# A change to a kernel

A Trainium2 kernel in raw Bass. Each change is traced through the code before it is run; then its result is given, and at the end why.

## The inputs

From the reference program:

~~~python
D_MODEL = 1024
BATCH = 1
SEQ = 512
DEPTH = 2
HEAD_DIM = 64
ROT_DIM = HEAD_DIM // 4
ROPE_THETA = 500000.0
NORM_EPS = 1e-6
Q_BLOCK = 128
D_FF = 2816
SB_HEADS = 4
NSA_HEADS = 8
NSA_GROUPS = 2
NSA_HPG = NSA_HEADS // NSA_GROUPS
NSA_CMP_LEN = 32
NSA_CMP_STRIDE = 16
NSA_CMP_HIDDEN = 2 * HEAD_DIM
NSA_SEL_LEN = 64
NSA_SEL_N = 16
NSA_WINDOW = 512
NSA_FORCED_SCORE = 1.0e4
DSA_HEADS = 4
DSA_IDX_HEADS = 8
DSA_IDX_DIM = 32
DSA_IDX_ROT = DSA_IDX_DIM // 4
DSA_TOPK = 256
SB_W = SB_HEADS * HEAD_DIM
NSA_QW = NSA_HEADS * HEAD_DIM
NSA_KVW = NSA_GROUPS * HEAD_DIM
DSA_QW = DSA_HEADS * HEAD_DIM
IN_WIDTHS = (SB_W, SB_W, SB_W,
             NSA_QW, NSA_KVW, NSA_KVW, NSA_KVW, NSA_KVW, NSA_KVW, NSA_KVW, 3 * NSA_HEADS,
             DSA_QW, HEAD_DIM, HEAD_DIM, DSA_IDX_HEADS * DSA_IDX_DIM, DSA_IDX_DIM, DSA_IDX_HEADS)
D_IN = sum(IN_WIDTHS)
DEPTH_2 = 1
HEADS_PER_GROUP = 8
DILATED_GROUPS = ((128, 1), (512, 4), (2048, 16))
N_GROUPS = len(DILATED_GROUPS)
def setup_inputs(seed=0):
    out = dict(first_inputs(seed))
    for name, value in second_inputs(seed + 1).items():
        if name != "x":
            out[name + "_2"] = value
    return out
def setup_inputs(seed=0):
    import zlib
    import numpy as np
    out = dict(_drawn_inputs(seed))
    spreads = {}
    factors = {'ffn1_norm': 2.922,
     'nsa_q_norm': 8.0,
     'nsa_k_norm': 8.0,
     'dsa_q_norm': 8.0,
     'dsa_k_norm': 8.0,
     'ffn2_norm': 4.012,
     'b_glu_2': 24.033,
     'b_conv_ln_2': 24.805,
     'rel_bias_table_2': 8.0,
     'g_pre_mix_2': 8.0,
     'b_dw_2': 31.689,
     'g_conv_ln_2': 8.0,
     'b_conv_out_2': 37.349,
     'g_post_mix_2': 8.0,
     'g_pre_ffn_2': 7.27,
     'g_post_ffn_2': 8.0}
    for name, (base, spread) in spreads.items():
        noise = np.random.default_rng([zlib.crc32(name.encode()), seed]).standard_normal(out[name].shape)
        drawn = base * np.exp(spread * noise) if base else spread * noise
        out[name] = jnp.asarray(drawn.astype(out[name].dtype))
    for name, factor in factors.items():
        out[name] = (out[name] * factor).astype(out[name].dtype)
    return out
~~~

## The kernel

This version passes the check below. Parts that the changes do not touch are left out, as marked.

~~~python
import math
import itertools
from contextlib import ExitStack
import numpy as np
import concourse.bass as bass
from concourse import mybir
P = 128
F32 = mybir.dt.float32
F32R = mybir.dt.float32r
ALU = mybir.AluOpType
ACT = mybir.ActivationFunctionType
AX = mybir.AxisListType
D, S, L = 1024, 512, 2
KD = D // P
TB = S // P
# ... lines 16 to 25 left out
HD, G, SB_H = 64, 2, 4
# ... lines 27 to 31 left out
NG, NH2, CW = 3, 8, 31
CU = S + CW - 1
# ... lines 34 to 41 left out
        self.nc, self.at, self.most = nc, start, start
    def tensor(self, name, cols, dtype=F32):
        t = self.nc.alloc_sbuf_tensor_at(name, [P, cols], dtype, offset=self.at)
        assert self.at + cols * 4 <= 229368, (name, self.at)
        self.at += -(-cols * 4 // 32) * 32
        return t
def program(nc, A, out, layers=L, dumps=()):
# ... lines 49 to 73 left out
    ident, ones = cst[:, 0:P], cst[:, P:2 * P]
# ... lines 75 to 88 left out
    o_hi = part3.tensor("o_hi", KD * S, F32R)
    o_lo = part3.tensor("o_lo", KD * S, F32R)
# ... lines 91 to 105 left out
    before = Place(nc, o_t_at)
# ... lines 107 to 115 left out
    def xc_made(q, part, g):
        rows = slice(64 * g, 64 * g + 64)
# ... lines 118 to 121 left out
        at = STRIDE * (q % 2) + 2 * i + 1
# ... lines 123 to 142 left out
    neg_m, den, coef = tables.tensor("neg_m", 80), idle.tensor("den", 80), part2.tensor("coef", 80)
# ... lines 144 to 160 left out
    def w2(kv):
        return gn[:, 1280 + kv * HD:1280 + (kv + 1) * HD]
# ... lines 163 to 173 left out
    y = nc.alloc_sbuf_tensor_at("y", [P, KD * S], F32, offset=h_hi_at)
    b2 = nc.alloc_sbuf_tensor_at("block2_columns", [P, B2_COLS], F32, offset=SBUF_END - B2_COLS * 4)
    start = Place(nc, arena)
    bias_tab = start.tensor("bias_table", NG * NH2)
# ... lines 178 to 184 stand in the diff
    m_hi2 = merge.tensor("m_hi2", KD * S, F32R)
    c_hi_at = merge.at
    c_hi = merge.tensor("c_hi", KD * S, F32R)
    c_lo = merge.tensor("c_lo", KD * S, F32R)
    o_lo2 = nc.alloc_sbuf_tensor_at("o_lo2", [P, 4 * S], F32R, offset=merge.at)
    sig2 = [merge.tensor(f"sig2_{i}", 2 * S) for i in range(3)]
# ... lines 191 to 210 stand in the diff
    bias_once = nc.dram_tensor("bias_once", (NG * NH2, BW), F32, kind="Internal").ap()
    bias_dram = nc.dram_tensor("bias_rows", (NG * NH2, P * BW), F32, kind="Internal").ap()
    def bc(name, i):
        return b2[:, B2[name][0] + i:B2[name][0] + i + 1]
# ... lines 215 to 221 stand in the diff
    raw_full = [sem(f"raw_full{s}") for s in range(SLOTS)]
    unit_hi, unit_lo, unit_used = sem("unit_hi_done"), sem("unit_lo_done"), sem("unit_used")
    arrived, released = sem("arrived"), sem("released")
    passed = sem("passed")
# ... lines 226 to 230 left out
    for n in ("gains_in bias_tab_in bias_mm bias_out_a bias_out_v glu qk_out o_out conv job_parts mean centred c_norm c_val c_hi c_lo ya_out x_post y_norm block_made sig_kept "
              "sq_summed stat_sum stat_std stat_rs stat_diag rstd h_f32 h_hi h_lo "
              "dve_step x_val x_hi x_lo pad sb_hi sb_lo sb_out v_out t_out turned roped small_out hid cmp_mm cmp_keys cmp_turned mixer_in zn head_sum head_std gates vcb_zero x_sent x_back gate_z ab_scaled sig_in0 sig_in1 "
              "job_red job_sc job_exp job_tr job_pv pt_out ring_in ring_out o_part gate up sig_ab rs_out xc_in split_hi split_lo coef cmp_scaled sb_z sb_sp sb_c sb_w sb_o sb_d sb_zm sb_abs sb_e sb_ln idx_acc "
              "cmp_exp cmp_sub merged_o o_hi o_lo o_tr sig branches part_sum m_val m_hi m_lo "
# ... lines 236 to 252 left out
    def split_hi(act, r, u):
# ... lines 254 to 256 left out
        nc.scalar.activation(w_hi[u % SLOTS][:], raw[u % SLOTS][:], ACT.Copy).then_inc(unit_hi, 1)
    def split_lo(dve, r, u):
        dve.wait_ge(unit_hi, SLOTS * r + u + 1)
        nc.vector.tensor_tensor(w_lo[u % SLOTS][:], raw[u % SLOTS][:], w_hi[u % SLOTS][:].bitcast(F32),
                                ALU.subtract).then_inc(unit_lo, 1)
    MIX1_UNITS, MIX1_EMPTY = 28, (26, 27)
    def first_gate_hi(act, r):
# ... lines 264 to 268 left out
        nc.scalar.activation(w_hi[u % SLOTS][:], raw[u % SLOTS][:], ACT.Copy).then_inc(unit_hi, 1 + len(MIX1_EMPTY))
    def first_gate_lo(dve, r):
        u = MIX1_UNITS
        dve.wait_ge(unit_hi, SLOTS * r + u + 1)
        nc.vector.tensor_tensor(w_lo[u % SLOTS][:], raw[u % SLOTS][:], w_hi[u % SLOTS][:].bitcast(F32),
                                ALU.subtract).then_inc(unit_lo, 1 + len(MIX1_EMPTY))
# ... lines 275 to 278 left out
    def unit_product(pe, r, u, dst, hi, lo, k0=0, n=8, first=True, last=True, late=None, each=None):
        pe.wait_ge(unit_lo, SLOTS * r + u + 1)
        for k in range(n):
            w = slice(k * P, (k + 1) * P)
# ... lines 283 to 290 left out
    def unit_part(pe, r, u, dst, first, end, arrive=False):
        if first == 0:
            pe.wait_ge(unit_lo, SLOTS * r + u + 1)
        for k in range(first, end):
            w = slice(k * P, (k + 1) * P)
# ... lines 296 to 312 left out
    def tile_sum_pe(pe, k, no, dst, done, squares=None):
        pe.wait_ge(s["sq"], no)
        for b in range(TB):
            of = sq[k % 2][:] if squares is None else squares[k]
            mm = nc.tensor.matmul(dst[:, b:b + 1], of[:, b * P:(b + 1) * P], inv_d, start=(k == 0 and b == 0), stop=(k == KD - 1),
                                  skip_group_check=True)
# ... lines 319 to 325 left out
    def stats_act(act, use, eps, sums=None):
        act.wait_ge(s["stat_sum"], use + 1)
        nc.scalar.activation(tiny[:, 0:TB], bank[7][:, 0:TB] if sums is None else sums[:, 0:TB], ACT.Sqrt, bias=eps).then_inc(s["stat_std"], 1)
    def stats_dve(dve, use):
        dve.wait_ge(s["stat_std"], use + 1)
        nc.vector.reciprocal(tiny[:, 4:4 + TB], tiny[:, 0:TB]).then_inc(s["stat_rs"], 1)
        dve.wait_ge(s["stat_rs"], use + 1)
        for b in range(TB):
            nc.vector.tensor_scalar(diag[:, b * P:(b + 1) * P], ident, tiny[:, 4 + b:5 + b], None,
                                    ALU.mult).then_inc(s["stat_diag"], 1)
        dve.wait_ge(s["rstd"], use + 1)
    def scaled_hi(act, xk, hk, gain):
        nc.scalar.activation(hk, xk, ACT.Copy, scale=gain).then_inc(s["h_hi"], 1)
    def scaled_lo(dve, xk, hk, lk, gain, no):
        dve.wait_ge(s["h_hi"], no)
        nc.vector.scalar_tensor_tensor(out=lk, in0=xk, scalar=gain, in1=hk.bitcast(F32), op0=ALU.mult,
                                       op1=ALU.subtract).then_inc(s["h_lo"], 1)
# ... lines 343 to 392 left out
    def ffn_act(act, f, r, g=None, last=False):
        fence(act, f)
        stats_act(act, 0, eps_col[:, 0:1])
        with act.Fori(0, FT // 2) as i:
            for t in range(2):
# ... lines 398 to 402 left out
                nc.scalar.activation(act_hi[:, bass.ds(2 * i * S + t * S, S)], val[t][:], ACT.Copy).then_inc(s["act_hi"], 1)
# ... lines 404 to 419 left out
    def ffn_dve(dve, f, r, g=None, last=False):
# ... lines 421 to 427 left out
        with dve.Fori(0, FT // 2) as i:
            for t in range(2):
                for gu in range(2):
                    split_lo(dve, r + i, 2 * t + gu + AHEAD)
                    if gu == 0:
                        dve.wait_ge(unit_used, SLOTS * (r + i) + 2 * t + 1 + 1)
                        dve.wait_ge(s["prod"], 2 * i + t + 1)
                        nc.vector.tensor_tensor(silu[t][:], bank[t][:], rs_ffn[:], ALU.mult).then_inc(s["gate"], 1)
# ... lines 436 to 438 left out
                nc.vector.tensor_tensor(val[t][:], silu[t][:], bank[2 + t][:], ALU.mult).then_inc(s["up"], 1)
                dve.wait_ge(s["up"], 2 * i + t + 1)
                nc.vector.tensor_tensor(val[t][:], val[t][:], rs_ffn[:], ALU.mult).then_inc(s["prod"], 1)
                dve.wait_ge(s["act_hi"], 2 * i + t + 1)
                a = bass.ds(2 * i * S + t * S, S)
                nc.vector.tensor_tensor(act_lo[:, a], val[t][:], act_hi[:, a].bitcast(F32),
                                        ALU.subtract).then_inc(s["act_lo"], 1)
# ... lines 446 to 472 left out
    def sum_squares(pool, use=0):
# ... lines 474 to 523 left out
    def mix1_pe(pe, f, r):
        unit_product(pe, r, 0, bank[0][:], h_hi, h_lo, each=s["h_lo"])
        unit_part(pe, r, 1, bank[1], 0, SPREAD_AT, arrive=True)
# ... lines 527 to 535 left out
        for u in (6, 7, 8, 9, 10, 11, 12, 13, 14, 15, 16, 18, 20, 22, 24, 25):
# ... lines 537 to 547 left out
            if u == 20:
                pe.wait_ge(s["hid"], 2)
                for g in range(G):
                    mm = nc.tensor.matmul(bank[KV_BANKS[0]][0:NC, 128 + g * HD:128 + (g + 1) * HD], hid[g][:, 0:NC], w2(0), start=True, stop=True,
                                          skip_group_check=True)
                mm.then_inc(s["cmp_keys"], 1)
            if u == 24:
                pe.wait_ge(s["hid"], 4)
                for g in range(G):
                    mm = nc.tensor.matmul(bank[KV_BANKS[1]][:, 128 + g * HD:128 + (g + 1) * HD], hid[2 + g][:, 0:P], w2(1), start=True, stop=True,
                                          skip_group_check=True)
                mm.then_inc(s["cmp_mm"], 1)
        pe.wait_ge(s["roped"], 13)
        nc.tensor.transpose(bank[KV_BANKS[0]][:, 0:NC], kcn[0:NC, 0:P], ident[0:NC, 0:NC]).then_inc(s["cmp_turned"], 1)
# ... lines 562 to 574 left out
    def mix1_act(act, f, r, l):
# ... lines 576 to 587 left out
        for u in range(MIX1_UNITS):
# ... lines 589 to 637 left out
            for c in range(3):
                for b, at in enumerate((10, 10, 11, 11) if c < 2 else (10, 10, 10, 10)):
                    if u == at + 4 * c:
                        n = norm_heads[c]
                        act.wait_ge(s["head_sum"], 4 * c + b + 1)
                        nc.scalar.activation(hstd[:, b * 8:b * 8 + n], hss[:, b * 8:b * 8 + n], ACT.Sqrt,
                                             bias=eps_col[:, 0:1], scale=1.0 / HD).then_inc(s["head_std"], 1)
# ... lines 645 to 658 left out
            if u == 24:
                act.wait_ge(s["head_sum"], 13)
                nc.scalar.activation(hstd[0:NC, 0:2], hss[0:NC, 0:2], ACT.Sqrt, bias=eps_col[0:NC, 0:1],
                                     scale=1.0 / HD).then_inc(s["head_std"], 1)
# ... lines 663 to 785 left out
        at, n = SB_CHUNKS[i]
# ... lines 787 to 804 left out
    def tile_of(q):
        n, kb = divmod(q - 5, 4)
# ... lines 807 to 825 left out
        b, at = divmod(q, JOBS)
        uses = [("turn", *tile_of(q))] if tile_of(q) else []
# ... lines 828 to 850 left out
    gate_pieces, gate_end, at = {}, {0: -1}, 24 + GATE_FIRST
# ... lines 852 to 883 left out
    def mix2_pe(pe, f, r):
# ... lines 885 to 903 left out
        def turn(n, kb):
            pe.wait_ge(s["job_exp"], 4 * n + 4)
            dst = ring(("turn", n, kb))
            for c in range(4):
                mm = nc.tensor.transpose(dst[:, c * P:(c + 1) * P], prob[n % 2][:, c * S + kb * P:c * S + (kb + 1) * P], ident)
            mm.then_inc(s["ring_in"], 1)
        def values(n, kb):
# ... lines 911 to 917 left out
            for h in range(2):
                rows = slice(64 * h, 64 * h + 64)
                if bt < 4:
                    v0 = kb * 512 + SB_H * HD + (bt // 2) * P + h * HD
# ... lines 922 to 1027 left out
    def mix2_act(act, f, r, l):
# ... lines 1029 to 1060 left out
        for q in range(SLOT_END + 1):
            b, at = divmod(q, JOBS)
            if 1 <= q <= SLOTS2:
# ... lines 1064 to 1068 left out
                nc.scalar.activation(prob[n % 2][:, c * S:c * S + w], neg_s[(q - 1) % 2][:, 0:w], ACT.Exp, scale=-1.0,
                                     bias=neg_m[:, m:m + 1], accum_out=den[:, m:m + 1]).then_inc(s["job_exp"], 1)
# ... lines 1071 to 1074 left out
                src = arrives(("turn", *tile_of(q)))
# ... lines 1076 to 1084 left out
            if b < TB and at == CMP_SCORES:
                for g in range(G):
                    src = arrives(("compressed", b, g))
                    if g == 0 and b > 0:
                        act.wait_ge(s["ring_in"], ring_no["turned", b - 1, 0] + 1)
                    nc.scalar.activation(cmp_s[:, g * P:(g + 1) * P], src[:, 0:P], ACT.Copy).then_inc(s["ring_out"], 1)
            if b < TB and at == CMP_TURN:
                src = arrives(("turned", b, 0))
                if b > 0:
                    act.wait_ge(s["ring_in"], ring_no["compressed out", b - 1, 0] + 1)
                nc.scalar.activation(cmp_t[:], src[:, 0:256], ACT.Copy).then_inc(s["ring_out"], 1)
                stick_high(b)
            if b < TB and at == CMP_OUT:
                src = arrives(("compressed out", b, 0))
                nc.scalar.activation(block_of(2, 4, b), src[:].rearrange("p (i t) -> p i t", i=4), ACT.Copy).then_inc(s["ring_out"], 1)
            if spread(q):
                g, w = group_no(*spread(q)), 512 if spread(q)[1] < 2 else 256
                src = arrives(("spread", *spread(q)))
                if g >= 2:
                    act.wait_ge(s["o_out"], g - 1)
                nc.scalar.activation(spread_c[g % 2][:, 0:w], src[:, 0:w], ACT.Copy).then_inc(s["ring_out"], 1)
            if b < TB and at == CMP_EXP:
                act.wait_ge(s["cmp_sub"], b + 1)
                nc.scalar.activation(cmp_p[:], cmp_s[:], ACT.Exp).then_inc(s["cmp_exp"], 1)
# ... lines 1109 to 1112 left out
    def mix2_pool(pool, f, l):
        fence(pool, f)
        pool.dma_start(gates_kept[0], gate_z[:]).then_inc(gate_sent, 16)
        for q in range(SLOT_END + 1):
# ... lines 1117 to 1119 left out
            if merged(q) and merged(q)[1] < 2:
                b, k = merged(q)
                g = 2 * b + k
                pool.wait_ge(s["ring_out"], ring_no["compressed out", b, 0] + 1)
# ... lines 1124 to 1128 left out
    def mix2_dve(dve, f, r):
        fence(dve, f)
        steps = [0]
        def link(ins):
            steps[0] += 1
            ins.then_inc(s["dve_step"], 1)
            dve.wait_ge(s["dve_step"], steps[0])
# ... lines 1136 to 1138 left out
        def stick(h, slot):
# ... lines 1140 to 1160 left out
            if slot in SUM_READ:
# ... lines 1162 to 1164 left out
                nc.vector.tensor_tensor(sb_z[:, at:at + n], sb_z[:, at:at + n], bank[6][:, 0:n], ALU.subtract).then_inc(s["sb_d"], 1)
        def index_sum(b, h):
            m, n = 8 * (b - 1) + h, (b + 1) * P
            dve.wait_ge(s["ring_out"], ring_no["index", b, h] + 1)
# ... lines 1169 to 1171 left out
            nc.vector.scalar_tensor_tensor(out=index_s[:, 0:n], in0=relu[m % 2][:, 0:n], scalar=sm[:, b, GATE + 24 + h:GATE + 25 + h],
                                           in1=prev, op0=ALU.mult, op1=ALU.add).then_inc(s["idx_acc"], 1)
        def compressed_shift(b):
            cs = cmp_s[:].rearrange("p (h c) -> p h c", h=8)
            dve.wait_ge(s["ring_out"], ring_no["compressed", b, 1] + 1)
# ... lines 1177 to 1179 left out
            nc.vector.tensor_tensor(cs, cs, cmp_m[:, 0:8].unsqueeze(2).to_broadcast([P, 8, NC]), ALU.subtract).then_inc(s["cmp_sub"], 1)
        def gate_of(b):
            return sm[:, b, GATE:GATE + 24].rearrange("p (h k) -> p k h", k=3)
        def compressed_scale(b):
# ... lines 1184 to 1189 left out
            nc.vector.tensor_tensor(cp, cp, cmp_m[:, 8:16].unsqueeze(2).to_broadcast([P, 8, NC]), ALU.mult).then_inc(s["cmp_scaled"], 1)
        def weigh(b, k):
            m, n = place(b, 2 * k), 8 if k < 2 else 4
            dve.wait_ge(s["job_exp"], m + n)
# ... lines 1194 to 1200 left out
            ins.then_inc(s["coef"], 1)
        def merge_out(b, k):
            g = group_no(b, k)
            dve.wait_ge(s["job_pv"], tile_no(last_batch(b, k), b) + 1)
            dve.wait_ge(s["ring_out"], ring_no["spread", b, k] + 1)
            if k < 2:
# ... lines 1207 to 1209 left out
                nc.vector.tensor_tensor(part_o[:], o_bank_of(b, k)[:], spread_c[g % 2][:], ALU.mult).then_inc(s["o_part"], 1)
                dve.wait_ge(s["o_part"], p + 1)
                dve.sem_inc(s["o_out"], 1)
            else:
                nc.vector.tensor_tensor(block_of(6, 2, b), o_bank_of(b, k)[:, 0:256].rearrange("p (i t) -> p i t", i=2),
                                        spread_c[g % 2][:, 0:256].rearrange("p (i t) -> p i t", i=2), ALU.mult).then_inc(s["o_out"], 1)
        def reduce(a):
# ... lines 1217 to 1220 left out
            if a >= 2:
                dve.wait_ge(s["job_exp"], a - 1)
# ... lines 1223 to 1232 left out
        for i, t in enumerate(QK_ORDER):
            dve.wait_ge(s["split_hi"], i + 1)
            nc.vector.tensor_tensor(tile(qk_lo, t), tile(heads_t, t), qk_hi_tile(t).bitcast(F32), ALU.subtract).then_inc(s["split_lo"], 1)
        dve.wait_ge(s["split_hi"], 10)
        nc.vector.tensor_tensor(kc_lo[:], kc_t[:], kc_hi[:].bitcast(F32), ALU.subtract).then_inc(s["split_lo"], 1)
# ... lines 1238 to 1266 left out
    def mix3_pe(pe, f, r):
# ... lines 1268 to 1271 left out
        for u in range(2, MERGE_UNITS):
# ... lines 1273 to 1278 left out
            if m == 0:
                pe.wait_ge(s["o_lo"], KD)
# ... lines 1281 to 1295 left out
    def mix3_act(act, f, r, gn_col, l):
# ... lines 1297 to 1302 left out
        for t in range(KD):
            nc.scalar.activation(tile(o_hi, t), tile(o_t, t), ACT.Copy).then_inc(s["o_hi"], 1)
# ... lines 1305 to 1310 left out
        for u in range(MERGE_UNITS):
# ... lines 1312 to 1322 left out
            nc.scalar.activation(tile(m_hi, m), val[0][:], ACT.Copy).then_inc(s["m_hi"], 1)
# ... lines 1324 to 1334 left out
    def mix3_dve(dve, f, r, gn_col):
        def scale_ab(m):
            dve.wait_ge(s[f"sig_in{m % 2}"], 16 * (m // 2 + 1))
            ab = sig_ab[m % 2][:].rearrange("p (e t) -> p e t", e=2)
            nc.vector.tensor_tensor(ab, ab, rs_full[:].unsqueeze(1).to_broadcast([P, 2, S]), ALU.mult).then_inc(s["ab_scaled"], 1)
        def gate_c(m):
            dve.wait_ge(unit_used, SLOTS * r + c_unit(m) + 1 + 1)
            nc.vector.tensor_tensor(sig_c[m % 3][:], c_bank(m)[:], rs_full[:], ALU.mult).then_inc(s["gate"], 1)
# ... lines 1343 to 1345 left out
        for t in range(KD):
            dve.wait_ge(s["o_hi"], t + 1)
            nc.vector.tensor_tensor(tile(o_lo, t), tile(o_t, t), tile(o_hi, t).bitcast(F32), ALU.subtract).then_inc(s["o_lo"], 1)
            if t == 1:
                split_lo(dve, r, GATE_SLOTS)
        for u in range(MERGE_UNITS):
# ... lines 1352 to 1364 left out
            nc.vector.tensor_tensor(sig_c[m % 3][:], sig_c[m % 3][:], branch_bank(m, 2)[:], ALU.mult).then_inc(s["branches"], 1)
# ... lines 1366 to 1370 left out
            nc.vector.tensor_tensor(tile(m_lo, m), val[0][:], tile(m_hi, m).bitcast(F32), ALU.subtract).then_inc(s["m_lo"], 1)
# ... lines 1372 to 1387 left out
    def bias_rows_pe(pe):
        pe.wait_ge(s["bias_tab_in"], 32)
        for g in range(NG):
            lhs = bias_tab[0:33, g * NH2:(g + 1) * NH2]
            hot = one_hot[0:33, g * BW:(g + 1) * BW]
            nc.tensor.matmul(bank[BIAS_BANKS[g][0]][0:NH2, :], lhs, hot[:, 0:512], start=True, stop=True)
            nc.tensor.matmul(bank[BIAS_BANKS[g][1]][0:NH2, 0:P], lhs, hot[:, 512:BW], start=True, stop=True).then_inc(s["bias_mm"], 1)
# ... lines 1395 to 1397 left out
    def bias_rows_act(act):
        for g in range(NG):
            act.wait_ge(s["bias_mm"], g + 1)
            row = bias_row[0:NH2, g * BW:(g + 1) * BW]
            nc.scalar.activation(row[:, 0:512], bank[BIAS_BANKS[g][0]][0:NH2, :], ACT.Copy)
            nc.scalar.activation(row[:, 512:BW], bank[BIAS_BANKS[g][1]][0:NH2, 0:P], ACT.Copy).then_inc(s["bias_out_a"], 1)
    def bias_rows_pool(pool):
        for g in range(NG):
            pool.wait_ge(s["bias_out_a"], g + 1)
            pool.dma_start(bias_once[g * NH2:(g + 1) * NH2], bias_row[0:NH2, g * BW:(g + 1) * BW]).then_inc(bias_made, 16)
    def bias_copies_pool(pool, l):
        n = NG * NH2 // L
        pool.wait_ge(bias_made, 16 * NG)
        rows = bias_once[bass.ds(n * l, n)].unsqueeze(1).to_broadcast([n, P, BW])
        pool.dma_start(bias_dram[bass.ds(n * l, n)].rearrange("h (a w) -> h a w", w=BW), rows).then_inc(bias_stored, 16)
    PAIRS = NH2 // 2
    VB = ([0, 1, 2, 3], [4, 5, 6, 7], [0, 1, 2, 3])
    GATES2, TAIL_FIRST = 8, 28 + 6 * PAIRS
# ... lines 1416 to 1423 left out
    def job2(n):
        return n // 8, n // 8 * 2 + n % 2, n % 8 // 2
    def qk_tile(p, h, i):
        return slice(64 * (h % 2), 64 * (h % 2) + 64), qk[p % 2], i * S
    def blk1_pe(pe, f, r):
# ... lines 1429 to 1449 left out
        def sc(n, burst):
# ... lines 1451 to 1456 left out
            for e in range(3 * burst, 3 * burst + 3):
                g, (p, h, b) = e // 2, job2(n + e % 2)
                w = spans(b)[0][g][1]
                half, t, q0 = qk_tile(p, h, 2 * g)
                _, _, k0 = qk_tile(p, h, 2 * g + 1)
# ... lines 1462 to 1465 left out
        def tr(n):
            _, _, b = job2(n)
            pe.wait_ge(s["job_exp"], n + 1)
            if n >= 1:
                pe.wait_ge(s["pt_out"], n)
            else:
# ... lines 1472 to 1500 stand in the diff
                pe.wait_ge(s["v_out"], 3 * TB)
                if 6 * p + i >= 2:
                    pe.wait_ge(s["qk_out"], 6 * p + i - 1)
                pe.wait_ge(unit_lo, SLOTS * r + u + 1)
                for k in range(KD):
                    w = slice(k * P, (k + 1) * P)
# ... lines 1507 to 1512 left out
        for e in range(GATES2):
            u = TAIL_FIRST + e
            if e < 2:
                pe.wait_ge(s["qk_out"], 6 * PAIRS - 1 + e)
# ... lines 1517 to 1519 left out
            for k in range(KD):
                w = slice(k * P, (k + 1) * P)
# ... lines 1522 to 1525 left out
                for lag in range(4):
                    for t in tail_slots((KD * e + k - lag) // KD, (k - lag) % KD):
                        slot(PAIRS - 1, t, lag)
    def blk1_act(act, f, r):
# ... lines 1530 to 1533 left out
        for u in range(12):
            split_hi(act, r, u + AHEAD)
            if u >= 8:
                act.wait_ge(unit_used, SLOTS * r + u + 1 + 1)
                for k in (2 * u - 16, 2 * u - 15):
                    act.wait_ge(s["h_f32"], k + 1)
                    nc.scalar.activation(tile(h_hi, k), val[k % 2][:], ACT.Copy).then_inc(s["h_hi"], 1)
            if u % 4 == 3:
# ... lines 1542 to 1544 left out
                for b in range(TB):
                    nc.scalar.activation(v2[:, b * 1536 + g * 512:b * 1536 + (g + 1) * 512], bank[VB[g][b]][:], ACT.Copy,
                                         scale=rstd_col(b)).then_inc(s["v_out"], 1)
        act.wait_ge(s["mixer_in"], 16)
        for u in range(12, 28):
            c, j = divmod(u - 12, 2)
            split_hi(act, r, u + AHEAD)
            if j == 1:
                act.wait_ge(unit_used, SLOTS * r + u + 1 + 1)
                if c >= 2:
                    act.wait_ge(s["glu"], c - 1)
                nc.scalar.activation(sq[c % 2][:], bank[5 + 2 * (c % 2)][:], ACT.Sigmoid, bias=bc("b_gate", c)).then_inc(s["sig"], 1)
        def slot(p, t):
            if 0 <= t - 2 < 8:
# ... lines 1559 to 1576 stand in the diff
                u = 28 + 6 * p + i
                split_hi(act, r, u + AHEAD)
                if p > 0:
                    slot(p - 1, 2 * i)
# ... lines 1581 to 1587 stand in the diff
            u = TAIL_FIRST + e
            split_hi(act, r, u + AHEAD)
            for k in range(KD):
                for t in tail_slots(e, k):
                    slot(PAIRS - 1, t)
            act.wait_ge(unit_used, SLOTS * r + u + 1 + 1)
# ... lines 1594 to 1600 stand in the diff
        stats_dve(dve, 0)
        nc.vector.tensor_copy(ssq[:], bank[6][:]).then_inc(s["rs_out"], 1)
        dve.wait_ge(s["rs_out"], 1)
        def normalised(k):
# ... lines 1605 to 1607 left out
            nc.vector.scalar_tensor_tensor(out=val[k % 2][:], in0=tile(x, k), scalar=gains[:, g:g + 1], in1=ssq[:],
                                           op0=ALU.mult, op1=ALU.mult).then_inc(s["h_f32"], 1)
        def normalised_lo(k):
            dve.wait_ge(s["h_hi"], k + 1)
            nc.vector.tensor_tensor(tile(h_lo, k), val[k % 2][:], tile(h_hi, k).bitcast(F32), ALU.subtract).then_inc(s["h_lo"], 1)
        taps = [(c, k) for c in range(KD) for k in range(CW)]
        at = [0]
        def convolve(count, tiles):
            while count > 0 and at[0] < len(taps) and taps[at[0]][0] < tiles:
                c, k = taps[at[0]]
                u0 = c * CU
# ... lines 1619 to 1621 left out
                if k == 0:
                    dve.wait_ge(s["glu"], c + 1)
                    ins = nc.vector.tensor_scalar(val[0][:], u_conv[:, u0:u0 + S], w, bc("b_dw", c), ALU.mult, ALU.add)
                else:
                    dst = val[0][:] if k < CW - 1 else u_conv[:, u0 + CW - 1:u0 + CU]
                    ins = nc.vector.scalar_tensor_tensor(out=dst, in0=u_conv[:, u0 + k:u0 + k + S], scalar=w, in1=val[0][:],
                                                         op0=ALU.mult, op1=ALU.add)
# ... lines 1629 to 1639 left out
        nc.vector.memset(u_conv[:], 0.0).then_inc(s["pad"], 1)
        dve.wait_ge(s["pad"], 1)
        for u in range(12, 28):
            c, j = divmod(u - 12, 2)
            split_lo(dve, r, u + AHEAD)
            if j == 1:
                dve.wait_ge(unit_used, SLOTS * r + u + 1 + 1)
                dve.wait_ge(s["sig"], c + 1)
                nc.vector.scalar_tensor_tensor(out=u_conv[:, c * CU + CW - 1:(c + 1) * CU], in0=bank[4 + 2 * (c % 2)][:],
# ... lines 1649 to 1662 stand in the diff
                g, a, (_, h, b) = e // 2, n + e % 2, job2(n + e % 2)
                c0, w = spans(b)[0][g]
# ... lines 1665 to 1671 stand in the diff
                                               op0=ALU.add, op1=ALU.min,
                                               accum_out=neg_m3[:, 4 * (e % 2) + g:4 * (e % 2) + g + 1]).then_inc(s["job_parts"], 1)
                if e == 4:
                    dve.wait_ge(s["job_parts"], 3 * n + 4)
                    nc.vector.tensor_reduce(neg_m2[:, n:n + 1], neg_m3[:, 0:3], AX.X, ALU.min).then_inc(s["job_red"], 1)
            if burst == 1:
                dve.wait_ge(s["job_parts"], 3 * n + 6)
                nc.vector.tensor_reduce(neg_m2[:, n + 1:n + 2], neg_m3[:, 4:7], AX.X, ALU.min).then_inc(s["job_red"], 1)
                dve.wait_ge(s["job_red"], n + 2)
        def slot(p, t):
# ... lines 1682 to 1687 left out
            else:
                convolve(4 if p < PAIRS - 1 else 7, KD)
        for p in range(PAIRS):
# ... lines 1691 to 1700 left out
        for e in range(GATES2):
            split_lo(dve, r, TAIL_FIRST + e + AHEAD)
            for k in range(KD):
                for t in tail_slots(e, k):
                    slot(PAIRS - 1, t)
        convolve(1000, KD)
    def blk1_pool(pool, f):
        fence(pool, f)
        pool.wait_ge(bias_stored, 16 * L)
        for h in range(NH2):
            if h >= 2:
                pool.wait_ge(s["job_red"], h // 2 * 8)
            for g in range(NG):
                src = bias_dram[g * NH2 + h][P - 1:P - 1 + P * (BW - 1)].rearrange("(a w) -> a w", w=BW - 1)
# ... lines 1715 to 1717 left out
        for e in range(GATES2):
# ... lines 1719 to 1721 left out
            pool.dma_start(gates_kept[e], tile(qk[PAIRS % 2], e % 2)).then_inc(gate_sent, 16)
# ... lines 1723 to 1726 left out
    def conv_bank(m):
        return bank[m % 2]
    def sig_of(m):
        return sig2[m % 2 if m not in (4, 5) else m - 2]
# ... lines 1731 to 1742 stand in the diff
                if i == 1 and spread:
                    spread_pe(pe, 0)
                if free[i]:
                    pe.wait_ge(s["ya_out"], free[i])
                for k in range(4):
                    if no == 0 and i == 0:
                        pe.wait_ge(s["o_lo"], max(k, 1) + 1)
# ... lines 1750 to 1762 stand in the diff
        unit_product(pe, r, 3, bank[3][:], h_hi, h_lo)
        pe.wait_ge(s["ssq_add"], 2 + KD)
        sum_pe(pe)
        attention_out(4, 2, (4, 0), (2, 3), spread=True)
# ... lines 1767 to 1785 left out
        for b in range(TB):
            nc.tensor.matmul(bank[5][:, b:b + 1], ssq[:, b * P:(b + 1) * P], inv_d, start=(b == 0), stop=False, skip_group_check=True)
        tile_sum_pe(pe, KD - 1, 2 * KD, bank[5], s["stat_sum"])
        spread_pe(pe, 1)
    def blk2_act(act, f, r):
        def gates_in(m):
            act.dma_start(sig_of(m)[:].rearrange("p (e t) -> p e t", e=2),
                          gates_kept[2 * m - 8:2 * m - 6].rearrange("e p t -> p e t")).then_inc(s[f"sig_in{m % 2}"], 16)
# ... lines 1794 to 1801 stand in the diff
            act.wait_ge(s["ssq_add"], k + 1)
            nc.scalar.activation(sq[k % 2][:], u_conv[:, k * CU + CW - 1:(k + 1) * CU], ACT.Square).then_inc(s["sq"], 1)
        def attention_out(u, no, banks):
            act.wait_ge(unit_used, SLOTS * r + u + 1 + 1)
            for i in range(2):
                nc.scalar.activation(tile(ya, 2 * no + i), bank[banks[i]][:], ACT.Copy).then_inc(s["ya_out"], 1)
# ... lines 1808 to 1829 left out
        for k in range(KD):
            act.wait_ge(s["c_norm"], k + 1)
            nc.scalar.activation(val[k % 2][:], val[k % 2][:], ACT.Silu, bias=bc("b_ln", k)).then_inc(s["c_val"], 1)
            act.wait_ge(s["c_val"], k + 1)
            nc.scalar.activation(tile(c_hi, k), val[k % 2][:], ACT.Copy).then_inc(s["c_hi"], 1)
# ... lines 1835 to 1848 left out
        for u in range(8, MIX_FIRST):
# ... lines 1850 to 1864 left out
            if m is not None:
                act.wait_ge(s["m_val"], m + 1)
                nc.scalar.activation(tile(m_hi2, m), val[m % 2][:], ACT.Copy).then_inc(s["m_hi"], 1)
# ... lines 1868 to 1880 left out
            nc.scalar.activation(x_sq[k], tile(x, k), ACT.Square).then_inc(s["sq"], 1)
    def blk2_dve(dve, f, r):
        fence(dve, f)
# ... lines 1884 to 1890 stand in the diff
            nc.vector.tensor_tensor(uk, uk, bank[5][:], ALU.subtract).then_inc(s["centred"], 1)
        for u in range(3, 7):
            split_lo(dve, r, u)
            if u == 5:
                stats_dve(dve, 0)
        for k in range(KD + 1):
            if k < KD:
                if k >= 2:
                    dve.wait_ge(s["c_lo"], k - 1)
                nc.vector.scalar_tensor_tensor(out=val[k % 2][:], in0=u_conv[:, k * CU + CW - 1:(k + 1) * CU],
                                               scalar=bc("g_ln", k), in1=bank[6][:], op0=ALU.mult, op1=ALU.mult).then_inc(s["c_norm"], 1)
            if k >= 1:
                dve.wait_ge(s["c_hi"], k)
                nc.vector.tensor_tensor(tile(c_lo, k - 1), val[(k - 1) % 2][:], tile(c_hi, k - 1).bitcast(F32),
                                        ALU.subtract).then_inc(s["c_lo"], 1)
# ... lines 1906 to 1909 left out
        for u in range(8, MIX_FIRST):
# ... lines 1911 to 1919 left out
            nc.vector.tensor_tensor(part2_[0][:], sig_of(m)[:, 0:S], tile(ya, m), ALU.mult)
            nc.vector.scalar_tensor_tensor(out=part2_[1][:], in0=conv_bank(m)[:], scalar=bc("b_conv_out", m),
                                           in1=sig_of(m)[:, S:2 * S], op0=ALU.add, op1=ALU.mult).then_inc(s["branches"], 1)
# ... lines 1923 to 1925 left out
            nc.vector.tensor_tensor(tile(m_lo2, m), val[m % 2][:], tile(m_hi2, m).bitcast(F32), ALU.subtract).then_inc(s["m_lo"], 1)
# ... lines 1927 to 1931 left out
        for k in range(KD + 1):
            if k < KD:
                if k >= 2:
                    dve.wait_ge(s["x_post"], k - 1)
                nc.vector.scalar_tensor_tensor(out=val[k % 2][:], in0=tile(y_mix, k), scalar=bc("g_post_mix", k), in1=bank[6][:],
                                               op0=ALU.mult, op1=ALU.mult).then_inc(s["y_norm"], 1)
# ... lines 1938 to 1954 left out
    def post_dve(dve):
        for k in range(KD):
# ... lines 1957 to 1960 left out
            nc.vector.scalar_tensor_tensor(out=val[k % 2][:], in0=tile(y, k), scalar=bc("g_post_ffn", k), in1=bank[6][:],
                                           op0=ALU.mult, op1=ALU.mult).then_inc(s["y_norm"], 1)
# ... lines 1963 to 1971 left out
    with nc.Block() as block:
        @block.sync
        def _(sp):
# ... lines 1975 to 1994 left out
        def _(pe):
# ... lines 1996 to 2008 left out
        def _(act):
# ... lines 2010 to 2034 left out
        def _(dve):
# ... lines 2036 to 2062 left out
        def _(pool):
# ... lines 2064 to 2093 left out
def mixer_units(a, l):
    w, parts, at = a["w_in"][l], {}, 0
    for name, width in (("sb_q", 256), ("sb_k", 256), ("sb_v", 256), ("nq", 512), ("nkc", 128), ("nvc", 128),
                        ("nks", 128), ("nvs", 128), ("nkw", 128), ("nvw", 128), ("gate", 24), ("dq", 256),
                        ("dk", HD), ("dv", HD), ("iq", 256), ("ik", IDX_D), ("iw", 8)):
        parts[name] = w[:, at:at + width]
# ... lines 2100 to 2197 left out
~~~

## The check

Each version is built for the chip and then run in the instruction-level simulator with its race detector on. The run must end, and the outputs must be finite and agree with the reference within bounds. A version can fail by a data race, a semaphore race, a deadlock, NaN or inf, wrong values, a read of memory that it has not written, or a refusal by the build. The simulator fills memory that was never written with NaN and refuses most reads of bytes that still belong to an earlier tile. The race detector takes semaphore waits and drains, with what follows from them, as order. Queue order serves between TensorE's matmuls and transposes, except in the row-tile case below; on another engine it does not order a compute instruction's write after an earlier compute instruction's read, whatever the distance. It also counts as data races, when nothing orders them, two engines on one PSUM bank and 32-partition quadrant, reads included; two matmuls from different row tiles of one tiling mode into one bank and quadrant; and two Pool instructions in which different Q7 cores both read or both write the same 16 partitions, the cores being counted from each operand's start partition. A wait on an engine's compute instruction covers its earlier compute instructions. Most reads of SBUF or PSUM bytes last written under another tensor's name are refused, padding included.

## Change 1, to the kernel above

~~~diff
--- before.py
+++ after.py
@@ -178,7 +178,7 @@
     one_hot = start.tensor("bias_one_hot", NG * BW)
     bias_row = start.tensor("bias_row", NG * BW)
     blk = Place(nc, arena)
-    u_conv = blk.tensor("u_conv", KD * CU)
+    u_conv = blk.tensor("u_conv", KD * CU + 16)
     merge = Place(nc, blk.at)
     m_lo2 = merge.tensor("m_lo2", KD * S, F32R)
     ya = nc.alloc_sbuf_tensor_at("ya", [P, KD * S], F32, offset=merge.at)
@@ -191,20 +191,20 @@
     sig2.append(nc.alloc_sbuf_tensor_at("sig2_3", [P, 2 * S], F32, offset=sq_at))
     x_sq = [sig2[(k // 2 + 3) % 4][:, k % 2 * S:(k % 2 + 1) * S] for k in range(KD)]
     part2_ = [merge.tensor(f"part2_{i}", S) for i in range(2)]
-    o2 = blk.tensor("o2", TB * NH2 * HD)
+    o2 = blk.tensor("o2", NH2 // 2 * S)
     split_o = Place(nc, blk.at)
     o_hi2 = split_o.tensor("o_hi2", 4 * S, F32R)
     v2 = blk.tensor("v2", TB * NG * 512)
     qk = [blk.tensor(f"qk{i}", 6 * S) for i in range(2)]
-    neg_s2, prob2, prob_t2 = (blk.tensor(n, 1280) for n in ("neg_s2_0", "prob2", "prob_t2"))
+    neg_s2, *prob_t2 = (blk.tensor(n, 1280) for n in ("neg_s2_0", "prob_t2_0", "prob_t2_1"))
     over_x = Place(nc, x_at)
     neg_s2 = [neg_s2, nc.alloc_sbuf_tensor_at("neg_s2_1", [P, 1280], F32, offset=sq_at)] + [over_x.tensor(f"neg_s2_{i}", 1280) for i in (2, 3)]
-    prob2 = [prob2, over_x.tensor("prob2_1", 1280)]
+    prob2 = neg_s2
+    spread_den = over_x.tensor("spread_den", P)
     assert over_x.at <= h_hi_at
     bias_t = [blk.tensor(f"bias_t{i}", 1280) for i in range(2)]
     neg_m3 = blk.tensor("neg_m3", 8)
     neg_m2, den2, rden2 = (blk.tensor(n, 32) for n in ("neg_m2", "den2", "rden2"))
-    o_bank_cols = slice(256, 256 + HD)
     y_mix = nc.alloc_sbuf_tensor_at("y_mix", [P, KD * S], F32, offset=c_hi_at)
     x_kept = nc.dram_tensor("x_kept", (P, KD * S), F32, kind="Internal").ap()
     gates_kept = nc.dram_tensor("gates_kept", (GATE_UNITS, P, S), F32, kind="Internal").ap()
@@ -215,7 +215,7 @@
     def tile(t, k, n=S):
         return t[:, k * n:(k + 1) * n]
     bank = [nc.alloc_psum_tensor(f"bank{i}", [P, S], F32) for i in range(8)]
-    o_bank = bank[5][:, 256:256 + HD]
+    o_bank, den_bank = bank[5][:, 256:256 + P], bank[5][:, 256 + P:256 + 2 * P]
     sem = nc.alloc_semaphore
     gains_loaded, consts_loaded = sem("gains_loaded"), sem("constants_loaded")
     loaded = [sem(f"x_loaded{i}") for i in range(4)]
@@ -1472,29 +1472,40 @@
                 pe.wait_ge(s["glu"], KD)
             for g in (1, 2, 0):
                 at, w = spans(b)[0][g]
-                if g == 0 and n >= 1:
-                    pe.wait_ge(s["o_out"], n)
+                if g == 0 and n >= 2:
+                    pe.wait_ge(s["o_out"], n // 2)
                 for kb in range(w // P):
-                    mm = nc.tensor.transpose(bank[5 + g][:, kb * P:(kb + 1) * P], prob2[n % 2][:, at + kb * P:at + (kb + 1) * P], ident)
+                    mm = nc.tensor.transpose(bank[5 + g][:, kb * P:(kb + 1) * P], prob2[n % 4][:, at + kb * P:at + (kb + 1) * P], ident)
             mm.then_inc(s["job_tr"], 1)
-        def pv(n):
-            p, h, b = job2(n)
-            pe.wait_ge(s["pt_out"], n + 1)
-            if n >= 1:
-                pe.wait_ge(s["o_out"], n)
+        def spread_rden(j):
+            pe.wait_ge(s["coef"], j + 1)
+            if j >= 1:
+                pe.wait_ge(s["ring_out"], j)
+            for e in range(2):
+                mm = nc.tensor.matmul(den_bank[64 * e:64 * e + 64, :], rden2[:, 2 * j + e:2 * j + e + 1].to_broadcast([P, HD]), ident,
+                                      start=True, stop=True, skip_group_check=True)
+            mm.then_inc(s["ring_in"], 1)
+        def pv(j):
+            p, h, b = job2(2 * j)
+            pe.wait_ge(s["pt_out"], 2 * j + 2)
+            if j >= 1:
+                pe.wait_ge(s["o_out"], j)
             parts = [(at + kb * P, g, b + 1 - w // P + kb) for g, (at, w) in enumerate(spans(b)[0]) for kb in range(w // P)]
             for i, (col, g, kb) in enumerate(parts):
-                v0 = kb * 3 * 512 + g * 512 + h * HD
-                mm = nc.tensor.matmul(o_bank, prob_t2[:, col:col + P], v2[:, v0:v0 + HD],
-                                      start=(i == 0), stop=(i == len(parts) - 1))
+                for e in range(2):
+                    v0 = kb * 3 * 512 + g * 512 + (h + e) * HD
+                    mm = nc.tensor.matmul(o_bank[64 * e:64 * e + 64, :], v2[:, v0:v0 + HD], prob_t2[e][:, col:col + P],
+                                          start=(i == 0), stop=(i == len(parts) - 1), skip_group_check=True)
             mm.then_inc(s["job_pv"], 1)
         def slot(p, t, lag):
-            if lag == 0 and 0 <= t - 3 < 8:
-                pv(8 * p + t - 3)
+            if lag == 0 and t % 2 == 0 and 0 <= t - 4 < 8:
+                pv((8 * p + t - 4) // 2)
             if lag in (0, 3) and t < 8 and t % 2 == 0:
                 sc(8 * p + t, lag // 3)
             if lag == 2 and 0 <= t - 2 < 8:
                 tr(8 * p + t - 2)
+                if t % 2 == 1:
+                    spread_rden((8 * p + t - 3) // 2)
         for p in range(PAIRS):
             for i in range(6):
                 u = 28 + 6 * p + i
@@ -1559,18 +1570,21 @@
                 n = 8 * p + t - 2
                 (c0, c1, c2), _ = spans(job2(n)[2])
                 act.wait_ge(s["job_tr"], n + 1)
-                if n >= 1:
-                    act.wait_ge(s["job_pv"], n)
+                if n >= 2 and n % 2 == 0:
+                    act.wait_ge(s["job_pv"], n // 2)
                 for g, (at, w) in enumerate((c0, c1, c2)):
-                    a = nc.scalar.activation(prob_t2[:, at:at + w], bank[5 + g][:, 0:w], ACT.Copy)
+                    a = nc.scalar.activation(prob_t2[n % 2][:, at:at + w], bank[5 + g][:, 0:w], ACT.Copy)
                 a.then_inc(s["pt_out"], 1)
+                if n % 2 == 1:
+                    act.wait_ge(s["ring_in"], n // 2 + 1)
+                    if n >= 3:
+                        act.wait_ge(s["o_out"], n // 2)
+                    nc.scalar.activation(spread_den[:], den_bank, ACT.Copy).then_inc(s["ring_out"], 1)
             if 0 <= t - 1 < 8:
                 n = 8 * p + t - 1
                 _, width = spans(job2(n)[2])
                 act.wait_ge(s["job_red"], n + 1)
-                if n >= 2:
-                    act.wait_ge(s["job_tr"], n - 1)
-                nc.scalar.activation(prob2[n % 2][:, 0:width], neg_s2[n % 4][:, 0:width], ACT.Exp, scale=-1.0, bias=neg_m2[:, n:n + 1],
+                nc.scalar.activation(prob2[n % 4][:, 0:width], neg_s2[n % 4][:, 0:width], ACT.Exp, scale=-1.0, bias=neg_m2[:, n:n + 1],
                                      accum_out=den2[:, n:n + 1]).then_inc(s["job_exp"], 1)
         for p in range(PAIRS):
             for i in range(6):
@@ -1581,7 +1595,7 @@
                     slot(p - 1, 2 * i + 1)
                 act.wait_ge(unit_used, SLOTS * r + u + 1 + 1)
                 if p >= 2 and i == 0:
-                    act.wait_ge(s["job_pv"], 8 * (p - 1))
+                    act.wait_ge(s["job_pv"], 4 * (p - 1))
                 nc.scalar.activation(qk[p % 2][:, i * S:(i + 1) * S], bank[i % 2][:], ACT.Copy,
                                      scale=QS if i % 2 == 0 else 1.0).then_inc(s["qk_out"], 1)
         for e in range(GATES2):
@@ -1594,7 +1608,7 @@
             if e >= 2:
                 act.wait_ge(gate_sent, SENT_BASE + 16 * (e - 1))
             if e == 0:
-                act.wait_ge(s["job_pv"], 8 * (PAIRS - 1))
+                act.wait_ge(s["job_pv"], 4 * (PAIRS - 1))
             nc.scalar.activation(tile(qk[PAIRS % 2], e % 2), bank[e % 2][:], ACT.Copy).then_inc(s["gate_z"], 1)
     def blk1_dve(dve, f, r):
         fence(dve, f)
@@ -1649,14 +1663,16 @@
                                                scalar=bc("b_value", c), in1=sq[c % 2][:], op0=ALU.add, op1=ALU.mult).then_inc(s["glu"], 1)
             convolve(4, (u - 11) // 2)
         def attended(p, t):
-            if 0 <= t - 3 < 8:
+            if t % 2 == 1 and 0 <= t - 3 < 8:
                 n = 8 * p + t - 3
-                _, h, b = job2(n)
-                dve.wait_ge(s["job_pv"], n + 1)
-                nc.vector.reciprocal(rden2[:, n:n + 1], den2[:, n:n + 1]).then_inc(s["dve_step"], 1)
-                dve.wait_ge(s["dve_step"], n + 1)
-                nc.vector.tensor_scalar(o2[:, b * 512 + h * HD:b * 512 + (h + 1) * HD], o_bank, rden2[:, n:n + 1], None,
-                                        ALU.mult).then_inc(s["o_out"], 1)
+                dve.wait_ge(s["job_exp"], n + 2)
+                nc.vector.reciprocal(rden2[:, n:n + 2], den2[:, n:n + 2]).then_inc(s["coef"], 1)
+            if t % 2 == 0 and 0 <= t - 4 < 8:
+                n = 8 * p + t - 4
+                at = p * S + job2(n)[2] * P
+                dve.wait_ge(s["ring_out"], n // 2 + 1)
+                dve.wait_ge(s["job_pv"], n // 2 + 1)
+                nc.vector.tensor_tensor(o2[:, at:at + P], o_bank, spread_den[:], ALU.mult).then_inc(s["o_out"], 1)
         def biased(n, burst):
             dve.wait_ge(s["job_sc"], n + burst + 1)
             for e in ((0, 2, 1), (4, 3, 5))[burst]:
@@ -1665,7 +1681,7 @@
                 if g == 0:
                     dve.wait_ge(bias_in[h % 2], 16 * 3 * (h // 2 + 1))
                     if a >= 4:
-                        dve.wait_ge(s["job_exp"], a - 3)
+                        dve.wait_ge(s["job_tr"], a - 3)
                 off = (256, 768, 1280)[g]
                 nc.vector.tensor_tensor_reduce(out=neg_s2[a % 4][:, c0:c0 + w], in0=bank[2 + e % 3][:, 0:w],
                                                in1=bias_t[h % 2][:, off - w:off], scale=-1.0, scalar=3e38,
@@ -1731,12 +1747,6 @@
     def blk2_pe(pe, f, r):
         unit_part(pe, r, 0, bank[2], 0, KD, arrive=True)
         fence_passed(pe, f)
-        def turn(t):
-            if t >= 2:
-                pe.wait_ge(s["o_lo"], t - 1)
-            for b in range(TB):
-                mm = nc.tensor.transpose(bank[t % 2][:, b * P:(b + 1) * P], o2[:, b * 512 + t * P:b * 512 + (t + 1) * P], ident)
-            mm.then_inc(s["o_tr"], 1)
         def attention_out(u, no, banks, free, spread=False):
             pe.wait_ge(unit_lo, SLOTS * r + u + 1)
             for i in range(2):
@@ -1750,13 +1760,9 @@
                     w = slice((4 * i + k) * P, (4 * i + k + 1) * P)
                     mm = three(bank[banks[i]][:], w_hi[u % SLOTS][:, w], w_lo[u % SLOTS][:, w], tile(o_hi2, k), tile(o_lo2, k), k == 0, k == 3)
             mm.then_inc(unit_used, 1)
-        turn(0)
-        turn(1)
         for k in range(KD):
             mm = nc.tensor.matmul(bank[5][:], inv_d_sq, u_conv[:, k * CU + CW - 1:(k + 1) * CU], start=(k == 0), stop=(k == KD - 1))
         mm.then_inc(s["mean"], 1)
-        turn(2)
-        turn(3)
         attention_out(1, 0, (3, 4), (0, 0))
         attention_out(2, 1, (0, 1), (0, 0))
         pe.wait_ge(s["ya_out"], 2)
@@ -1794,8 +1800,7 @@
         fence(act, f)
         act.dma_start(x[:], x_kept).then_inc(s["x_back"], 16)
         for t in range(4):
-            act.wait_ge(s["o_tr"], t + 1)
-            nc.scalar.activation(tile(o_hi2, t), bank[t % 2][:], ACT.Copy).then_inc(s["o_hi"], 1)
+            nc.scalar.activation(tile(o_hi2, t), tile(o2, t), ACT.Copy).then_inc(s["o_hi"], 1)
         act.wait_ge(gate_sent, SENT_BASE + 16 * GATES2)
         def square(k):
             act.wait_ge(s["centred"], k + 1)
@@ -1884,7 +1889,7 @@
         dve.sem_inc(s["x_new"], 2)
         for t in range(4):
             dve.wait_ge(s["o_hi"], t + 1)
-            nc.vector.tensor_tensor(tile(o_lo2, t), bank[t % 2][:], tile(o_hi2, t).bitcast(F32), ALU.subtract).then_inc(s["o_lo"], 1)
+            nc.vector.tensor_tensor(tile(o_lo2, t), tile(o2, t), tile(o_hi2, t).bitcast(F32), ALU.subtract).then_inc(s["o_lo"], 1)
         dve.wait_ge(s["mean"], 1)
         for k in range(KD):
             uk = u_conv[:, k * CU + CW - 1:(k + 1) * CU]
~~~

### Trace

1. Hunks in order.
- Tensors: `u_conv` grows by 16 columns, `o2` becomes `NH2 // 2 * S`, `prob_t2` becomes a pair, `prob2 = neg_s2`, `spread_den` stands over x, `o_bank_cols` goes.
- PSUM: `o_bank` is bank 5 columns 256:384, `den_bank` is bank 5 columns 384:512.
- PE: `tr` waits `o_out` at n // 2 and reads `prob2[n % 4]`. New `spread_rden(j)` uses `coef`, `ring_out`, `ring_in`. `pv(j)` now handles two heads with a transposed output, and the slot schedule changes.
- ACT: waits on `job_pv` are halved, `prob_t2[n % 2]` is used, a `den_bank` copy is added, the exp is in place, and the `job_tr` wait before it goes. Two `job_pv` constants change from 8 to 4 per pair.
- DVE: `attended` splits into an odd-slot reciprocal and an even-slot multiply, and `biased` waits on `job_tr`.
- Block 2: the `turn` transposes, `o_tr` and the PSUM reads give way to direct reads of `o2`.

2. Space. `u_conv` was 8*542 = 4336 columns = 17344 bytes, a multiple of 32; it is now 17408. `o2` was 4*8*64 = 2048 and is 4*512 = 2048. The 1280-column trio stays a trio, so `blk` and `merge` each move by 64 bytes. The total cannot be formed because the arena start is not printed. The memset covers `u_conv[:]` whole, new columns included.

3. Does `prob2 = neg_s2` lose data? Job n is written by DVE into `neg_s2[n % 4]`, overwritten in place by Exp, and read by `tr(n)`. DVE for a=4 waits `job_tr` 1, which is `tr(0)` done; for a=31 it waits 28, which is `tr(27)`. The g == 0 part comes first for each a (e order 0, 2, 1 then 4, 3, 5), so one wait covers all three. The removed ACT wait guarded a separate buffer; the Exp now writes bytes whose earlier reader is covered through `job_tr`, DVE and `job_red`.

4. Does that wait deadlock? `biased(n, 0)` in slot n needs `tr(n-3)`, issued at slot n-1 lag 2, before `sc(n, 0)`. That transpose needs exp(n-3), in ACT slot n-2. No cycle appears in the printed order; the DVE slot body itself is left out.

5. Semaphore counts for a pair, j=0: `attended` at t=3 waits `job_exp` 2 and raises `coef` to 1. PE slot 3 lag 2 runs `tr(1)` then `spread_rden(0)`, which waits `coef` 1 and raises `ring_in` to 1. ACT in slot 3 copies job 1, raises `pt_out` to 2, waits `ring_in` 1, copies `den_bank`, and raises `ring_out` to 1. PE slot 4 lag 0 runs `pv(0)` after `pt_out` 2. DVE slot 4 waits `ring_out` 1 and `job_pv` 1, then raises `o_out` to 1. For j=15 the same holds with 16. Counts agree.

6. Values. `spread_rden` takes a stationary [128, 64] broadcast of `rden2` and moving `ident`, giving rden of query n in each of 64 rows. `pv` takes v2 [128, 64] and `prob_t2[e]` [128, 128], giving [64, 128] at partitions 0 or 64. These are different column tiles with full rows, and each start flag clears only its own two quadrants. Layout `p * S + b * P` gives heads 2p and 2p+1 on partitions, which is what the transposed tiles held before. The arithmetic is sound.

7. Bank 5 is now touched by `tr` (g = 0), `spread_rden` and `pv` on PE, by two ACT copies, and by the DVE multiply. Is each PE write ordered against each read? First, the DVE read for j-1: `tr(2j+1)` waits `o_out` at (2j+1)//2 = j, so it is past before `spread_rden(j)`. That pair is ordered.

8. Next, ACT's copy of job 2j+1 against `spread_rden(j)`. ACT: `act.wait_ge(s["job_tr"], n + 1)` and then `bank[5 + g][:, 0:w]` with g = 0, which is bank 5 on all partitions. PE after `mm.then_inc(s["job_tr"], 1)` calls `spread_rden`, whose waits are `coef` j+1 and `ring_out` j. For j=0, only `coef` 1.
`coef` 1 follows the reciprocal after `job_exp` 2. Exp of job 1 lies in ACT slot 2, before the `prob_t2` copy of job 1 in ACT slot 3. So `coef` says nothing of that copy. `ring_out` j is the previous pair's. `tr(1)` waited `pt_out` 1, which is job 0's copy only.
Therefore, once `tr(1)` is complete, ACT reads bank 5 columns 0:w while PE may write bank 5 columns 384:512, both across all four quadrants. Could ACT's wait on `ring_in` order them? It stands after the copy, so it orders only the later `den_bank` read. Nothing closes this. The Trainium skill's PSUM page says disjoint columns of one bank and quadrant still collide between two engines.

9. Does it recur? For j=7, `spread_rden(7)` follows `tr(15)` with `coef` 8 and `ring_out` 7, while ACT's job 15 copy needs only `job_tr` 16. The last, j=15, is the same with 31. Every pair has it.

10. The `den_bank` copy against `pv(j)`: `pv(0)` waits `pt_out` 2, raised before ACT's `den_bank` read, and `o_out` only for j >= 1, giving the previous pair. No `ring_out` j+1 stands before `pv(j)`. PE writing bank 5 columns 256:384 and ACT reading 384:512 are therefore unordered as well. The following `tr(2j+2)` waits `o_out` j+1, which is after `ring_out`, so that one is ordered.

11. `prob_t2[n % 2]` rewrite: at n=2 ACT waits `job_pv` 1, which is `pv(0)`, the reader of both buffers; n=3 follows in ACT order. `spread_den` rewrite for n=3 waits `o_out` 1, the DVE reader. Both close.

12. Block 2: `o_tr` loses its producer and its only printed waiter together. ACT reads `o2` after the fence; DVE reads `o2` after `o_hi`. `m_lo2` overlies `o2`, but its writes come much later, after `ya_out` products. PE banks 0 and 1 lose their transpose traffic, and `attention_out` still waits `o_lo`.

13. Weighing: counts, values and space show no fault. Two unordered bank 5 pairs remain, the first at `spread_rden(0)` beside ACT's copy of job 1, and the second at `pv(0)` beside the `den_bank` copy. Both are missing-order faults on every pair and need no unusual schedule to be reported. The forecast is a PSUM bank conflict reported as a data race.

Verdict before the run: it fails with a data race (chance of passing: 5 in 100).

### Result

The version failed with a data race.

~~~text
PsumBankConflict: PSUM bank conflict (core 0): PE WRITE(bank5) and the earlier Activation READ(bank5) both use PSUM bank 5, partitions 0-31, and nothing orders them: the earlier instruction is Activation instruction #1525 and engine PE is only synchronized with Activation instructions through #1524.
Prior Instruction I-10442 : ACT Activation wait:S[job_tr]>=2 out=[dt.float32@prob_t2_1_169_set:[[1280, 128], [1, 128]]] in=[dt.float32@bank5_set:[[512, 128], [1, 128]], 0, 1, 0] func=ActivationFunctionType.Copy 
Current Instruction I-5508 :  PE Matmult wait:S[coef]>=1 out=[dt.float32@bank5_set+384:[[512, 64], [1, 128]]] in=[dt.float32@constants_64_set:[[384, 128], [1, 128]], dt.float32@rden2_179_set:[[32, 128], [0, 64]]] start_tensor_calc=True stop_tensor_calc=True tile_size=(128, 64) tile_position=(0, 0) 
~~~

## Trying a fix

Step 8 found it: Activation #1525 (`job_tr` 2) reads bank 5 while `spread_rden(0)` (`coef` 1) writes from column 384, ordered only through #1524. `spread_rden(j)` needs `pt_out` 2j+2. Step 10's pair needs `ring_out` j+1 before `pv(j)`.

~~~diff
--- before.py
+++ after.py
@@ -1480,4 +1480,5 @@
         def spread_rden(j):
             pe.wait_ge(s["coef"], j + 1)
+            pe.wait_ge(s["pt_out"], 2 * j + 2)
             if j >= 1:
                 pe.wait_ge(s["ring_out"], j)
@@ -1489,4 +1490,5 @@
             p, h, b = job2(2 * j)
             pe.wait_ge(s["pt_out"], 2 * j + 2)
+            pe.wait_ge(s["ring_out"], j + 1)
             if j >= 1:
                 pe.wait_ge(s["o_out"], j)
~~~

Both bank 5 reads by ACT now end before the PE write that follows. The new risk is deadlock: ACT raises `pt_out` 2j+2 before it waits on `ring_in`, and the `den_bank` copy needs only `ring_in` j+1 and `o_out` j, both from earlier work, so no cycle appears. Counts and space are unchanged. The remaining risk is a fault in left-out lines, such as the DVE slot body or the reuse of x by `spread_den`. Chance of passing: 83 in 100.

The patched version passed the check.

The `pt_out` wait removes the reported conflict, and the pass confirms that the two waits close no cycle in the built program; the patched version was not run on a chip. It cures the fault and keeps the whole change. Given up are the overlaps of `spread_rden(j)` with the copy of job 2j+1 and of `pv(j)` with the `den_bank` copy. The `ring_out` wait was not tested alone; for it, step 10's argument stands.

## Why change 1 failed

The deciding rule, stated by the Trainium skill's page on PSUM, is one engine at a time per bank and quadrant. The page measures collisions at disjoint columns, with error 1004 and corrupted reads, so a chip is exposed whenever the two overlap (not run).

Before the change, PE wrote `o_bank` in bank 5 behind `pe.wait_ge(s["pt_out"], n + 1)`, which followed ACT's copy, and ACT had no `den_bank` to read.

The trace in hindsight. Step 8 decided it, down to the two instructions that the message prints. Step 10's second pair follows from the printed waits, so far as the left-out lines of the PE loop hold no other that orders it, but the message does not reach it and no run tested it separately; the patched version orders it all the same.

Step 12's timing of the `m_lo2` writes rested partly on left-out lines, as did step 4's DVE order.

To carry over. When a small matmul is added into spare columns of a PSUM bank, list every other engine's access to that bank and quadrant, and check that waits, direct or through another engine, put each of them wholly before or wholly after the matmul; a semaphore raised from an earlier instruction of that engine does not cover a later copy.
